# A change to a kernel

A Trainium2 kernel in Tile. Each change is traced through the code before it is run; then its result is given, and at the end why.

## The inputs

From the reference program:

~~~python
D_MODEL = 1024
BATCH = 1
SEQ = 256
DEPTH = 2
CHUNK = 64
N_MEM = 256
D_MIX = D_MODEL
D_GLA = D_MIX // 2
D_SGU = D_MIX - D_GLA
GLA_HEADS = 4
D_QK = D_GLA // 2
GLA_DK = D_QK // GLA_HEADS
GLA_DV = D_GLA // GLA_HEADS
GATE_RANK = 16
GATE_TEMP = 16.0
SGU_GROUPS = 4
SGU_BLOCK = 128
SGU_CH = D_SGU // SGU_GROUPS
XATTN_HEADS = 4
XATTN_DH = D_MODEL // XATTN_HEADS
N_EXPERTS = 16
N_EXPERT_GROUPS = 4
EXPERTS_PER_GROUP = N_EXPERTS // N_EXPERT_GROUPS
TOP_K = 2
D_EXPERT = D_MODEL // 2
DN_ALPHA = (2.0 * DEPTH) ** 0.25
DN_BETA = (8.0 * DEPTH) ** -0.25
LN_EPS = 1e-5
RMS_EPS = 1e-6
D_IN = 2 * D_QK + 2 * D_GLA + GATE_RANK + 2 * D_SGU
N_EVEN = (DEPTH + 1) // 2
N_ODD = DEPTH // 2
HEAD_DIM = 64
NEG = -1e30
BIG = 1e30
NORM_EPS = 1e-6
N_BUCKETS = 32
MAX_DISTANCE = 1024
N_BIAS_HEADS = 8
NSA_HEADS = 8
NSA_KV_HEADS = 2
NSA_GROUP = NSA_HEADS // NSA_KV_HEADS
CMP_LEN = 32
CMP_STRIDE = 16
CMP_HIDDEN = 256
SLC_BLOCK = 64
SLC_TOPN = 16
NSA_WINDOW = 512
NSA_QBLOCK = 128
def setup_inputs(seed=0):
    out = dict(first_inputs(seed))
    for name, value in second_inputs(seed + 1).items():
        if name != "x":
            out[name + "_2"] = value
    return out
def setup_inputs(seed=0):
    import zlib
    import numpy as np
    out = dict(_drawn_inputs(seed))
    spreads = {}
    factors = {'final_norm_2': 2.877,
     'norm_mix_2': 3.256,
     'nsa_pos_k_2': 8.0,
     'mla_q_norm_2': 6.135,
     'mla_kv_norm_2': 6.065,
     'swa_sinks_2': 8.0}
    for name, (base, spread) in spreads.items():
        noise = np.random.default_rng([zlib.crc32(name.encode()), seed]).standard_normal(out[name].shape)
        drawn = base * np.exp(spread * noise) if base else spread * noise
        out[name] = jnp.asarray(drawn.astype(out[name].dtype))
    for name, factor in factors.items():
        out[name] = (out[name] * factor).astype(out[name].dtype)
    return out
~~~

## The kernel

This version passes the check below. Parts that the changes do not touch are left out, as marked.

~~~python
import math
from contextlib import ExitStack
import numpy as np
import concourse.bass as bass
import concourse.tile as tile
from concourse import mybir
from concourse._compat import with_exitstack
FT = mybir.dt.float32
FR = mybir.dt.float32r
BF = mybir.dt.bfloat16
I32 = mybir.dt.int32
AF = mybir.ActivationFunctionType
OP = mybir.AluOpType
AX = mybir.AxisListType
PSUM = bass.MemoryType.PSUM
T = 256
D = 1024
NK = D // 128
E = 16
# ... lines 20 to 51 left out
def kernel_body(ctx: ExitStack, tc: tile.TileContext, a: dict, out: bass.AP, stop=None, skip=0):
    nc = tc.nc
    V, S, G, PE, SP = nc.vector, nc.scalar, nc.gpsimd, nc.tensor, nc.sync
# ... lines 55 to 63 left out
    def t2(name, shape, dt=FT):
        return act.tile(list(shape), dt, name=name, tag="t2", bufs=6)
    def t1(name, shape, dt=FT):
        return act.tile(list(shape), dt, name=name, tag="t1", bufs=6)
    def tiny(name, shape, dt=FT):
        return act.tile(list(shape), dt, name=name, tag="tiny", bufs=12)
    def acc(name, shape=(128, 512)):
        return psum.tile(list(shape), FT, name=name, tag="acc", bufs=4)
    def wk(name, shape=(128, 512)):
        return psum.tile(list(shape), FT, name=name, tag="wk", bufs=3)
    def ov(name, shape=(128, 512)):
        return psum.tile(list(shape), FT, name=name, tag="ov", bufs=1)
# ... lines 76 to 111 left out
        eng.tensor_tensor(lo, src, hi.bitcast(FT), op=OP.subtract)
# ... lines 113 to 122 left out
    def affine(dst, src, scale, bias, eng=None):
# ... lines 124 to 148 left out
    ident = ctile([128, 128], name="ident")
    V.tensor_scalar(ident, jp, 0.0, None, op0=OP.is_equal)
    identr = ctile([128, 128], FR, name="identr")
    V.tensor_copy(identr, ident)
    after = ctile([128, 128], name="after")
    V.tensor_scalar(after, jp, 0.0, None, op0=OP.is_lt)
    V.memset(after[64:128, 0:64], 0.0)
    before = ctile([128, 128], BF, name="before")
    V.tensor_scalar(before, jp, 0.0, None, op0=OP.is_gt)
    flip = ctile([128, 128], name="flip")
    G.iota(flip, pattern=[[1, 128]], base=-127, channel_multiplier=1, allow_small_or_imprecise_dtypes=True)
    V.tensor_scalar(flip, flip, 0.0, None, op0=OP.is_equal)
# ... lines 161 to 172 left out
    slots = ctile([128, 2, 64], name="slots")
    G.iota(slots, pattern=[[0, 2], [1, 64]], base=1, channel_multiplier=0,
           allow_small_or_imprecise_dtypes=True)
    tokid = ctile([128, 1], name="tokid")
    G.iota(tokid, pattern=[[0, 1]], base=0, channel_multiplier=1, allow_small_or_imprecise_dtypes=True)
    zerob = ctile([128, 128], BF, name="zerob")
# ... lines 179 to 190 left out
        for tt in range(2):
# ... lines 192 to 195 left out
        V.tensor_scalar(csn, csn, 1.0, None, op0=OP.add)
        V.reciprocal(csn, csn)
        V.tensor_tensor(cs, csn, col("c", 0, 8), op=OP.mult)
    def tables():
# ... lines 200 to 203 left out
        S.dma_start(rb, bass.AP(tensor=a["rbias"].tensor, offset=a["rbias"].offset, ap=[[0, 128], [E, 2], [1, E]]))
        oh = act.tile([33, 512], FT, name="onehot", tag="t2", bufs=6)
# ... lines 206 to 210 left out
        for n, w in zip(("w_router", "router_w"), raw):
            wr.append(ctile([128, NK, 2 * E], FR, name=n))
            split(wr[-1][:, :, 0:E], wr[-1][:, :, E:2 * E], w)
        vp = wk("vp", (128, 512))
        PE.matmul(vp[0:8, :], tb, oh, start=True, stop=True)
        vr = act.tile([8, 512], FT, name="vr", tag="t2", bufs=6)
        cp(vr, vp[0:8, :])
        S.dma_start(vd, vr)
    def rsqrt(v, n, pre, eps, name="rs"):
        m = tiny(name + "m", [128, n])
        V.tensor_scalar(m, v, pre, eps, op0=OP.mult, op1=OP.add)
        y = tiny(name, [128, n])
        V.tensor_scalar(y.bitcast(I32), m.bitcast(I32), 1, None, op0=OP.arith_shift_right)
        V.tensor_scalar(y.bitcast(I32), y.bitcast(I32), -1.0, 1597463007.0, op0=OP.mult, op1=OP.add)
        V.tensor_scalar(m, m, -0.5, None, op0=OP.mult)
        h = tiny(name + "h", [128, n])
        for _ in range(3):
# ... lines 228 to 235 left out
    def to_T(dst, zs, g, b):
        for q in range(4):
            p = acc("tp", (128, 2, T))
            t = t2("xf", [128, 2, T])
            for j in range(2):
                f = 2 * q + j
                for tt in range(2):
                    PE.transpose(p[:, j, tt * 128:(tt + 1) * 128], zs[tt][:, f * 128:(f + 1) * 128], ident)
# ... lines 244 to 247 left out
    def row_bcast(vec, name):
        t = act.tile([128, D], FT, name=name, tag="b4", bufs=4)
        for q in range(2):
            p = wk("bc", (128, 4, 128))
            for j in range(4):
                PE.transpose(p[:, j, :], vec[:, 4 * q + j:4 * q + j + 1].to_broadcast([128, 128]), ident)
# ... lines 254 to 256 left out
        for tt in range(2):
            SP.dma_start(out[0, tt * 128:(tt + 1) * 128, :], tiles[tt])
    def normalise(x, z, scale, bias, eng):
        for q in range(2):
            s = slice(q * 512, (q + 1) * 512)
            if eng == "S":
                S.activation(z[:, s], x[:, s], AF.Identity, bias=0.0 if bias is None else bias, scale=scale)
            elif bias is None:
                V.tensor_scalar(z[:, s], x[:, s], scale, None, op0=OP.mult)
            else:
                V.tensor_scalar(z[:, s], x[:, s], scale, bias, op0=OP.mult, op1=OP.add)
    def ln_norm(hps, alpha, resid):
        zs = []
        mv = tiny("mv", [128, 2, 2])
        for tt in range(2):
            z = act.tile([128, D], FT, name="z", tag="z", bufs=4)
            st = tiny("st", [128, 2, 6])
            for q in range(2):
                s = slice(q * 512, (q + 1) * 512)
# ... lines 276 to 280 left out
        nb = tiny("nb", [128, 2])
        V.scalar_tensor_tensor(nb, mv[:, :, 0], -1.0, rs, op0=OP.mult, op1=OP.mult)
        for tt in range(2):
# ... lines 284 to 294 left out
    def token_major(zs, l, i, eng=G):
        nonlocal xk
        rows = []
        for j in range(2):
            t = act.tile([128, D], FT, name="lnrow", tag="b4", bufs=4)
            src = a["ln_rows"]
            S.dma_start(t, bass.AP(tensor=src.tensor, offset=src.offset + ((3 * l + i) * 2 + j) * D, ap=[[0, 128], [1, D]]))
            rows.append(t)
        xk = []
        for tt in range(2):
            t = act.tile([128, D], FT, name="xtok", tag="xtok", bufs=2)
# ... lines 306 to 308 left out
    def three(out, lhs, rhs, first, last, **kw):
        for i, (x, y) in enumerate(((0, 0), (0, 1), (1, 0))):
            PE.matmul(out, lhs[x], rhs[y], start=first and i == 0, stop=last and i == 2, **kw)
    def out_proj(o, name, *idx):
        h = [[acc("h") for _ in range(2)] for _ in range(2)]
        for q in range(2):
            for k, wh, wl in cut(name, *idx, cuts=CUT512, i=q):
                for tt in range(2):
                    ts = slice(tt * 128, (tt + 1) * 128)
                    three(h[tt][q], (o[0][:, k, ts], o[1][:, k, ts]), (wh, wl), k == 0, k == NK - 1)
        return h
    def lane(name, shape=(128, 512)):
        turn[2] += 1
        return (wk if turn[2] % 4 else ov)(name, shape)
    def proj_T(w, blocks, src, emit, bank=lane):
        ps = [bank("pj", (128, 2, T)) for _ in range(0, len(blocks), 2)]
        for k, wh, wl in w:
            for j, c in enumerate(blocks):
                cs_ = slice(c, c + 128)
                three(ps[j // 2][:, j % 2, :], (wh[:, cs_], wl[:, cs_]), (src[0][:, k, :], src[1][:, k, :]),
                      k == 0 and j % 2 == 0, k == NK - 1, skip_group_check=True)
        for i, p in enumerate(ps):
            n = min(2, len(blocks) - 2 * i)
            emit(2 * i, n, p[:, :n, :])
    def to(dst, scale=None):
        def emit(j, n, p):
            if scale is None:
                cp(dst[:, j:j + n, :], p)
            else:
                S.activation(dst[:, j:j + n, :], p, AF.Copy, scale=scale)
        return emit
    def proj(w, c0, c1, src, name="pr", bank=lane):
        ps = [bank(name) for _ in range(2)]
        for k, wh, wl in w:
            for tt in range(2):
                ts = slice(tt * 128, (tt + 1) * 128)
                three(ps[tt][:, :c1 - c0], (src[0][:, k, ts], src[1][:, k, ts]), (wh[:, c0:c1], wl[:, c0:c1]),
                      k == 0, k == NK - 1)
        return ps
    def select_top2(p, weigh, name):
        n = 2 * E
        cmp = t1("cmp", [128, 2 * E * 4])
        eq = t1("eq", [128, 2 * E * 4])
        pe = p.rearrange("p t (g e) -> p (t g) e", e=4)
        a0 = pe[:, :, :, None].to_broadcast([128, 8, 4, 4])
        a1 = pe[:, :, None, :].to_broadcast([128, 8, 4, 4])
        c4 = cmp.rearrange("p (g e f) -> p g e f", e=4, f=4)
        e4 = eq.rearrange("p (g e f) -> p g e f", e=4, f=4)
        lo = lower4[:, None, :, :].to_broadcast([128, 8, 4, 4])
        V.tensor_tensor(c4, a1, a0, op=OP.is_gt)
        V.tensor_tensor(e4, a1, a0, op=OP.is_equal)
        V.tensor_tensor(e4, e4, lo, op=OP.mult)
        V.tensor_tensor(c4, c4, e4, op=OP.add)
        rank = tiny("rank", [128, n])
        V.tensor_reduce(rank, cmp.rearrange("p (g f) -> p g f", f=4), axis=AX.X, op=OP.add)
        sel = tiny("sel", [128, n])
        V.tensor_scalar(sel, rank, 2.0, None, op0=OP.is_lt)
        pf = p.rearrange("p t e -> p (t e)")
        sp = tiny("spv", [128, n])
        V.tensor_tensor(sp, sel, pf, op=OP.mult)
        gs = tiny("gs", [128, 8])
        V.tensor_reduce(gs, sp.rearrange("p (g f) -> p g f", f=4), axis=AX.X, op=OP.add)
        g3 = gs.rearrange("p (t g) -> p t g", g=4)
        b0 = g3[:, :, :, None].to_broadcast([128, 2, 4, 4])
        b1 = g3[:, :, None, :].to_broadcast([128, 2, 4, 4])
        gc = tiny("gc", [128, 32])
        ge = tiny("ge", [128, 32])
        gc4 = gc.rearrange("p (t g f) -> p t g f", g=4, f=4)
        ge4 = ge.rearrange("p (t g f) -> p t g f", g=4, f=4)
        lo2 = lower4[:, None, :, :].to_broadcast([128, 2, 4, 4])
        V.tensor_tensor(gc4, b1, b0, op=OP.is_gt)
        V.tensor_tensor(ge4, b1, b0, op=OP.is_equal)
        V.tensor_tensor(ge4, ge4, lo2, op=OP.mult)
        V.tensor_tensor(gc4, gc4, ge4, op=OP.add)
        gr = tiny("gr", [128, 8])
        V.tensor_reduce(gr, gc.rearrange("p (g f) -> p g f", f=4), axis=AX.X, op=OP.add)
        V.tensor_scalar(gr, gr, 1.0, None, op0=OP.is_lt)
        m = tiny("m", [128, 2, E])
        V.tensor_tensor(m.rearrange("p t (g e) -> p (t g) e", e=4), sel.rearrange("p (g e) -> p g e", e=4),
                        gr[:, :, None].to_broadcast([128, 8, 4]), op=OP.mult)
        gate = act.tile([128, 2, E], FT, name="gate", tag="gate", bufs=1)
        V.tensor_tensor(gate, m, weigh, op=OP.mult)
        sm = tiny("gsum", [128, 2])
        V.tensor_reduce(sm, gate, axis=AX.X, op=OP.add)
        V.reciprocal(sm, sm)
        V.tensor_tensor(gate, gate, sm[:, :, None].to_broadcast([128, 2, E]), op=OP.mult)
        return m, gate
    def moe(second, zs, hT, g, b, names, l, between=lambda: None):
        zh, zl = pair("yz", (128, 2, D))
        for tt in range(2):
            V.tensor_copy(zh[:, tt, :], zs[tt])
            G.tensor_tensor(zl[:, tt, :], zs[tt], zh[:, tt, :].bitcast(FT), op=OP.subtract)
        lt = wk("lt", (2 * E, T))
        for k in range(NK):
            for i in range(2):
                PE.matmul(lt, wr[int(second)][:, k, :], hT[i][:, k, :], start=k == 0 and i == 0,
                          stop=k == NK - 1 and i == 1)
        lts = t1("lts", [2 * E, T])
        V.tensor_copy(lts, lt)
        lg = wk("lg", (128, 2, E))
        for tt in range(2):
            PE.matmul(lg[:, tt, :], lts[:, tt * 128:(tt + 1) * 128], twice, start=True, stop=True)
        between()
        p = tiny("prob", [128, 2, E])
        if second:
            aff = tiny("aff", [128, 2, E])
            S.activation(aff, lg, AF.Exp, scale=-1.0)
            V.tensor_scalar(aff, aff, 1.0, None, op0=OP.add)
            V.reciprocal(aff, aff)
            V.tensor_tensor(p, aff, rb[:, 1:2, :].to_broadcast([128, 2, E]), op=OP.add)
            m, gate = select_top2(p, aff, "b")
        else:
            V.tensor_tensor(p, lg, rb[:, 0:1, :].to_broadcast([128, 2, E]), op=OP.add)
            mx = tiny("mx", [128, 2])
            V.tensor_reduce(mx, p, axis=AX.X, op=OP.max)
            V.tensor_tensor(p, p, mx[:, :, None].to_broadcast([128, 2, E]), op=OP.subtract)
# ... lines 425 to 427 left out
            V.tensor_tensor(p, p, mx[:, :, None].to_broadcast([128, 2, E]), op=OP.mult)
            m, gate = select_top2(p, p, "a")
        mb = act.tile([128, 2, E], BF, name="mb", tag="mb", bufs=1)
        V.tensor_copy(mb, m)
        pp = wk("pos", (128, 3, E))
# ... lines 433 to 436 left out
        PE.matmul(pp[:, 2, :], onesb, mb[:, 1, :], start=False, stop=True)
        posm = act.tile([128, 2, E], FT, name="posm", tag="posm", bufs=1)
        V.scalar_tensor_tensor(posm, pp[:, 0:2, :], 1.0, m, op0=OP.add, op1=OP.mult)
        cnt = act.tile([1, E], I32, name="cnt", tag="cnt", bufs=2)
        V.tensor_copy(cnt, pp[0:1, 2, :])
        y = [[acc("y") for _ in range(2)] for _ in range(2)]
        for tt in range(2):
            for c in range(2):
                PE.matmul(y[tt][c], zerob, zerob[:, None, :].to_broadcast([128, 4, 128]), start=True, stop=False, skip_group_check=True)
        def choose(e0, n, pos):
            sel = t2("sel", [128, 2, n * 64], FR)
            for tt in range(2):
                V.tensor_tensor(sel[:, tt, :].rearrange("p (e s) -> p e s", e=n),
                                slots[:, 0:1, :].to_broadcast([128, n, 64]),
                                pos[:, tt, e0:e0 + n, None].to_broadcast([128, n, 64]), op=OP.is_equal)
            return sel
        def gather(sel, xg, w, f0, bank):
            per = 512 // w
            ps = bank("xg", (128, per, w))
            for j in range(per):
                fs = slice((f0 + j) * 128, (f0 + j + 1) * 128)
                for i, z in enumerate((zh, zh, zl, zl)):
                    PE.matmul(ps[:, j, :], z[:, i % 2, fs], sel[:, i % 2, :], start=i == 0, stop=i == 3)
            turn[0] += 1
# ... lines 461 to 509 stand in the diff
                for i in range(2):
                    for c in range(2):
# ... lines 512 to 546 stand in the diff
            return act.tile([128, NK, 256], FT, name="xg", tag="xh" if i % 2 else "xl", bufs=1)
        xg = slots_of(0)
        for f0 in (0, 2):
            gather(sel, xg, 256, f0, wk)
# ... lines 551 to 557 stand in the diff
            ws = (expert(names[0], l, e), expert(names[1], l, e), expert(names[2], l, e, n=D))
            if i == 2 and e + 2 < E:
                nsel = choose(e + 2, 4, posm)
                nxg = slots_of(e // 4 + 1)
# ... lines 562 to 582 stand in the diff
        wa2 = act.tile([17, 256], FT, name="wa2", tag="wa2", bufs=1)
        S.dma_start(wa2, a["w_a2"][:, l])
        wsT = act.tile([128, 4, 128], FT, name="wsT", tag="wsT", bufs=1)
        S.dma_start(wsT, a["w_s"][:, l])
        V.memset(wsT[64:128, :, 0:64], 0.0)
        tm = t2("tm", [128, 4, 128])
        S.dma_start(tm.rearrange("p a b -> p (a b)"),
                    bass.AP(tensor=a["b_s"].tensor, offset=a["b_s"].offset + 512 * l, ap=[[0, 128], [1, 512]]))
        rw = acc("rw", (128, 4, 128))
        PE.matmul(rw.rearrange("p a b -> p (a b)"), onesf, wsT.rearrange("p g t -> p (g t)"),
                  start=True, stop=True)
        for gi in range(4):
            V.scalar_tensor_tensor(tm[:, gi, :], rw[:, gi, :], col(f"sgu_b{l}", gi), tm[:, gi, :],
                                   op0=OP.mult, op1=OP.add)
        yT = pair("y")
        def wi(i):
            return cut("w_in", l, cuts=IN_CUTS, i=i)
        kt = t2("kt", [128, 2, 256])
        at_ = t1("at", [128, 2, 16])
        for tt, p in enumerate(proj(wi(0), 0, 272, xT, "kp")):
            V.tensor_copy(at_[:, tt, :], p[:, 256:272])
            V.tensor_copy(kt[:, tt, :], p[:, :256])
        pa = acc("pal", (16, T))
        for tt in range(2):
            PE.transpose(pa[:, tt * 128:(tt + 1) * 128], at_[:, tt, :], ident)
        al = t1("al", [17, T])
# ... lines 609 to 611 left out
        for tt in range(2):
            PE.matmul(zp[:, tt, :], al[:, tt * 128:(tt + 1) * 128], wa2, start=True, stop=True)
        lg = t2("lgz", [128, 2, 256])
        S.activation(lg, zp, AF.Abs)
        S.activation(lg, lg, AF.Exp, scale=-1.0)
        S.activation(lg, lg, AF.Ln, bias=1.0)
        V.scalar_tensor_tensor(lg, zp, 0.0, lg, op0=OP.min, op1=OP.subtract)
        qT = t2("qT", [128, 2, T])
        proj_T(wi(1), (0, 128), xT, to(qT, 0.125))
        dp, db = acc("dp", (128, 2, 256)), acc("db", (128, 2, 4))
        for tt in range(2):
# ... lines 623 to 626 left out
        ex = t2("ex", [128, 2, 256])
        S.activation(ex, dp, AF.Exp, scale=1.0 / 16)
        eb = tiny("eb", [128, 2, 2, 2])
        S.activation(eb.rearrange("p t j c -> p t (j c)"), db, AF.Exp, scale=1.0 / 16)
        V.tensor_tensor(ex, kt, ex, op=OP.mult)
        kd = ex
        vt = b4("vt", [128, 2, 512])
        for tt, p in enumerate(proj(wi(2), 0, 512, xT, "vp")):
# ... lines 635 to 637 left out
        for c in range(4):
# ... lines 639 to 644 left out
            sn = t1("state", [128, 2, 128])
# ... lines 646 to 652 left out
            if c == 0:
                op = [acc("o", (128, 2, 2, 128)) for _ in range(2)]
# ... lines 655 to 662 left out
        vs = [t2("vs", [128, 4, 128]) for _ in range(2)]
        st6 = t1("st6", [128, 8, 6])
        mv = tiny("mv4", [128, 8, 2])
        for tt in range(2):
# ... lines 667 to 672 left out
        for tt in range(2):
            for gi in range(4):
                i = 4 * tt + gi
                V.tensor_scalar(vs[tt][:, gi, :], vs[tt][:, gi, :], mv[:, i, 0:1], rs[:, i:i + 1],
                                op0=OP.subtract, op1=OP.mult)
        rp = proj(wi(4), 0, 512, xT, "rp")
        for tt in range(2):
            mp = wk("mp", (128, 4, 128))
            for gi in range(4):
                PE.matmul(mp[:, gi, :], vs[tt][:, gi, :], wsT[:, gi, :], start=True, stop=True)
# ... lines 683 to 685 left out
        ss = tiny("ss", [128, 8])
        for tt in range(2):
            sq = t1("sq", [128, 128])
# ... lines 689 to 691 left out
        V.tensor_scalar(rs, rs, 0.5, None, op0=OP.mult)
        for tt in range(2):
            sr = t2("sr", [128, 512])
            S.activation(sr, rp[tt], AF.Tanh, scale=0.5)
            V.scalar_tensor_tensor(sr, sr, 1.0, rp[tt], op0=OP.add, op1=OP.mult)
            yg = t2("yg", [128, 4, 128])
# ... lines 698 to 700 left out
            tp = acc("ytp", (128, 4, 128))
            for h in range(4):
                PE.transpose(tp[:, h, :], yg[:, h, :], ident)
            for h in range(4):
                V.tensor_scalar(yg[:, h, :], tp[:, h, :], col(f"gla_g{l}", h), None, op0=OP.mult)
            ts = slice(tt * 128, (tt + 1) * 128)
# ... lines 707 to 710 left out
        for tt in range(2):
            ts = slice(tt * 128, (tt + 1) * 128)
# ... lines 713 to 721 left out
    def memory():
        memT = b8("memh", dt=FR), b8("meml", dt=FR)
        load_pair(*memT, a["memT"])
        return memT
    def mem_kv(l, kT=None):
# ... lines 727 to 730 left out
        vm = b8("vm", (128, 2, D))
# ... lines 732 to 740 left out
        fill()
        for q in range(2):
            for tt, p in enumerate(proj(cut("wv_x", l, cuts=CUT512, i=q), 0, 512, memT, "vmp")):
                cp(vm[:, tt, q * 512:(q + 1) * 512], p)
        return kT, vm
    def xattn(l, kT, vm):
        qT = []
        oT = pair("yx")
        def scores(h):
            ps = wk("s", (128, 2, T))
            for tt in range(2):
                for j in range(2):
                    PE.matmul(ps[:, tt, :], qT[2 * h + j][:, tt * 128:(tt + 1) * 128], kT[:, 2 * h + j, :],
                              start=j == 0, stop=j == 1)
            mx = tiny("mxx", [128, 2])
            V.tensor_reduce(mx, ps, axis=AX.X, op=OP.max)
            V.tensor_scalar(mx, mx, -1.0 / 16, None, op0=OP.mult)
            p = t2("p", [128, 2, T])
            sm = tiny("smx", [128, 2])
            for tt in range(2):
                S.activation(p[:, tt, :], ps[:, tt, :], AF.Exp, bias=mx[:, tt:tt + 1], scale=1.0 / 16,
# ... lines 762 to 766 left out
        def values(h, p):
            tp = wk("pt", (128, 2, T))
            for mt in range(2):
                for tt in range(2):
                    PE.transpose(tp[:, mt, tt * 128:(tt + 1) * 128], p[:, tt, mt * 128:(mt + 1) * 128], ident)
            pT = t2("pT", [128, 2, T])
            cp(pT, tp)
            po = wk("po", (128, 2, T))
# ... lines 775 to 779 left out
        ps = []
        for q in range(2):
# ... lines 782 to 784 left out
            ps += [scores(2 * q), scores(2 * q + 1)]
        for h in range(4):
            values(h, ps[h])
# ... lines 788 to 791 left out
    def ada_cut(l, n, pe):
        p = None
        if pe:
            p = ov("ap", (128, 128))
        else:
            s = act.tile([128, 512], FT, name="as", tag="as", bufs=1)
        for k0, t in units("ada_w", l, chunk=n * CW):
            for i in range(t.shape[1]):
                k = k0 + i
                ck = cs[:, k:k + 1]
                if pe:
                    for c in range(4):
                        PE.matmul(p[c * 32:(c + 1) * 32, :], ck.to_broadcast([128, 32]), t[:, i, c * 128:(c + 1) * 128],
                                  start=k == 0, stop=k == NK - 1)
# ... lines 806 to 809 left out
        if not pe:
            yield
            p = ov("ap", (128, 128))
# ... lines 813 to 817 left out
        p = ov("at", (128, 128))
        PE.transpose(p, r, ident)
# ... lines 820 to 826 left out
    def fill(n=1, pe=False):
        for _ in range(n):
            advance()
            while pe and cuts_open:
                advance()
            g = ada_cut(*cuts_left.pop(0), pe)
            next(g)
            cuts_open.append(g)
# ... lines 835 to 848 left out
        for tt in range(2):
# ... lines 850 to 859 left out
        for tt in range(2):
# ... lines 861 to 866 left out
        for tt in range(2):
# ... lines 868 to 892 left out
        S.dma_start(tabs, bass.AP(tensor=a["tabs"].tensor, offset=a["tabs"].offset, ap=[[0, 128], [33, 8], [1, 33]]))
# ... lines 894 to 897 left out
        for tt in range(2):
# ... lines 899 to 912 left out
    class Attend:
# ... lines 914 to 916 left out
        def scores(self):
# ... lines 918 to 921 left out
            for i, h in enumerate(heads):
                ps = wk("as")
# ... lines 924 to 947 left out
        def values(self):
            ss, sm = self.ss, self.sm
            for i, h in enumerate(self.heads):
                for tt, cs_ in PART:
                    V.tensor_scalar(ss[:, i, cs_], ss[:, i, cs_], sm[:, i, tt:tt + 1], None, op0=OP.mult)
                tp = wk("atp", (128, 3, 128))
# ... lines 954 to 956 left out
                pT = t2("apT", [128, 384])
                cp(pT, tp.rearrange("p a b -> p (a b)"))
                o = self.po(h)
                PE.matmul(o, self.vfun(h, 0), pT[:, 0:256], start=self.start, stop=False, skip_group_check=True)
                PE.matmul(o[:, 128:256], self.vfun(h, 1), pT[:, 256:384], start=False, stop=self.stop,
                          skip_group_check=True)
    def attend(jobs, ahead=2):
        wait = []
# ... lines 965 to 971 left out
    def half(t, h, *rest):
        s = (h % 2) * 64
        return t[(slice(s, s + 64),) + rest]
    def dup_copy(dst, ps):
        for kv in range(2):
            for c in range(2):
                cp(dst[c * 64:c * 64 + 64, kv, :], ps[kv * 64:kv * 64 + 64, :])
    def even_mixer(hT, vd):
        bc = act.tile([128, 2, 8, 15], FT, name="bc", tag="t1", bufs=6)
        bias = hankel(vd, bc)
        posk = act.tile([128, 2, 2, 16], FT, name="pos", tag="pos", bufs=1)
        S.dma_start(posk, a["nsa_pos"])
        cw2 = act.tile([128, 2, 2, 64], FT, name="cw2", tag="wsT", bufs=1)
# ... lines 985 to 988 left out
        win = [t2("win", [128, 16, 32]) for _ in range(2)]
        for w in win:
            V.memset(w[:, :, 30:32], 0.0)
        ksd, kwd = t2("ksd", [128, 2, T]), t2("kwd", [128, 2, T])
        def emit(j, n, p):
            for m in range(2):
# ... lines 995 to 997 left out
                for kv in range(2):
                    for par in range(2):
                        base = p[kv * 64:kv * 64 + 64, m, par:par + 1]
                        src = bass.AP(tensor=base.tensor, offset=base.offset,
                                      ap=[list(base.ap[0]), [2, 16], [16, 15]])
                        V.tensor_tensor(win[m][par * 64:par * 64 + 64, :, kv * 15:kv * 15 + 15], src,
                                        posk[par * 64:par * 64 + 64, m, par, :, None].to_broadcast([64, 16, 15]),
# ... lines 1005 to 1008 left out
        fill()
        cmpd = act.tile([128, 2, 15], FT, name="kcmp", tag="kcmp", bufs=1)
        vcmp = act.tile([15, 2, 64], FT, name="vcmp", tag="t1", bufs=6)
        for i, name in enumerate(("ck_w1", "cv_w1")):
# ... lines 1013 to 1017 left out
            part = t1("part", [128, 256])
# ... lines 1019 to 1038 left out
        fill()
        vsv, vwv = t1("vsv", [128, 2, 128]), t1("vwv", [128, 2, 128])
        gt = act.tile([128, 2, 8, 3], FT, name="gt", tag="gt", bufs=1)
        for tt, p in enumerate(proj(wi(2), 0, 280, hT, "vwp")):
            S.activation(gt[:, tt].rearrange("p h c -> p (h c)"), p[:, 256:280], AF.Exp, scale=-1.0)
            S.activation(vsv[:, tt, :], p[:, 0:128], AF.Copy)
            S.activation(vwv[:, tt, :], p[:, 128:256], AF.Copy)
        V.tensor_scalar(gt, gt, 1.0, None, op0=OP.add)
# ... lines 1047 to 1051 left out
        V.tensor_scalar(late, tokid, 30.5, None, op0=OP.is_gt)
        V.tensor_scalar(gc[:, :, 0], gc[:, :, 0], late, None, op0=OP.mult)
        oT = pair("ye")
        po = [acc("poA", (128, 2, T)) for _ in range(2)]
        def po_of(h):
            return po[h // 4][(h % 2) * 64:(h % 2) * 64 + 64, (h % 4) // 2, :]
        cps = [wk("cs", (128, 8, 16)) for _ in range(2)]
        for h in range(8):
            for tt in range(2):
                PE.matmul(cps[h % 2][:, (h // 2) * 2 + tt, 0:15], half(qa, h, h // 2, slice(tt * 128, tt * 128 + 128)),
                          half(cmpd, h, h // 4, slice(None)), start=True, stop=True)
        sc = t1("cmps", [128, 8, 2, 15])
# ... lines 1064 to 1066 left out
        cm = tiny("cmm", [128, 8, 2])
        V.tensor_reduce(cm, sc, axis=AX.X, op=OP.max)
        V.tensor_tensor(sc, sc, cm[:, :, :, None].to_broadcast([128, 8, 2, 15]), op=OP.subtract)
        S.activation(sc, sc, AF.Exp)
        V.tensor_reduce(cm, sc, axis=AX.X, op=OP.add)
        V.reciprocal(cm, cm)
        V.tensor_tensor(cm, cm, gc, op=OP.mult)
        V.tensor_tensor(sc, sc, cm[:, :, :, None].to_broadcast([128, 8, 2, 15]), op=OP.mult)
        for h0 in range(0, 8, 2):
            tp = wk("ctp", (15, 2, T))
            for i in range(2):
                for tt in range(2):
                    PE.transpose(tp[:, i, tt * 128:(tt + 1) * 128], sc[:, h0 + i, tt, :], ident)
            pT = t2("cpT", [15, 2, T])
            cp(pT, tp)
            for i in range(2):
                PE.matmul(po_of(h0 + i), vcmp[:, (h0 + i) // 4, :], pT[:, i, :], start=(h0 + i) % 4 < 2, stop=False,
                          skip_group_check=True)
        def branch(br, kd, vv):
            return [Attend([h0, h0 + 1], lambda h: [(half(qa, h, h // 2), half(kd, h, h // 4))],
                           lambda h, s: vv[:, s, (h // 4) * 64:(h // 4) * 64 + 64],
                           lambda h: bias[:, h, :],
                           lambda hs: gt[:, :, hs[0]:hs[-1] + 1, br].rearrange("p t h -> p h t"),
# ... lines 1090 to 1097 left out
        for tt, p in enumerate(proj(wi(5), 0, 512, hT, "vbp", acc)):
            cp(vb[:, tt, :], p)
        fill()
        po2 = [acc("poB", (128, 2, T)) for _ in range(2)]
# ... lines 1102 to 1108 left out
    def odd_mixer(hT, vd):
        bias = hankel(vd)
        near = act.tile([128, 128], FT, name="near", tag="t1", bufs=6)
        V.tensor_scalar(near, jp, 0.0, NEG, op0=OP.is_le, op1=OP.mult)
        V.tensor_tensor(bias[:, :, 0:128], bias[:, :, 0:128], near[:, None, :].to_broadcast([128, 8, 128]),
                        op=OP.add)
        rope = act.tile([128, 2, T], FT, name="rope", tag="t2", bufs=6)
# ... lines 1116 to 1120 left out
        cqT = t2("cqT", [128, 2, T])
        ckT = t1("ckT", [128, T])
        for tt, p in enumerate(proj(wi(0), 0, 384, hT, "cp")):
            r1 = rms_rows(p[:, 0:256], 256)
            r2 = rms_rows(p[:, 256:384], 128)
            cn = t2("cn", [128, 384])
            V.tensor_scalar(cn[:, 0:256], p[:, 0:256], r1, None, op0=OP.mult)
            V.tensor_scalar(cn[:, 256:384], p[:, 256:384], r2, None, op0=OP.mult)
            tp = wk("cnt", (128, 3, 128))
            for j in range(3):
                PE.transpose(tp[:, j, :], cn[:, j * 128:(j + 1) * 128], ident)
            ts = slice(tt * 128, tt * 128 + 128)
            for j in range(2):
                V.tensor_scalar(cqT[:, j, ts], tp[:, j, :], col("qn", j), None, op0=OP.mult)
            V.tensor_scalar(ckT[:, ts], tp[:, 2, :], col("kvn"), None, op0=OP.mult)
        fill()
        qd = b4("qd", [128, 4, T])
        proj_T(wi(1), (0, 128, 256, 384), hT, to(qd, 0.125))
        def rotate(dst, pa, pb):
            ta = t2("ra", [128, 2, T])
# ... lines 1141 to 1143 left out
        kr = t1("kr", [128, T])
        kdd = t2("kdd", [128, 2, T])
        def emit(j, n, p):
            ta = t2("ra", [64, 2, T])
# ... lines 1148 to 1153 left out
        vdv = t1("vdv", [128, 2, 128])
        for tt, p in enumerate(proj(wi(3), 0, 128, hT, "vdp")):
            cp(vdv[:, tt, :], p[:, :128])
        fill()
# ... lines 1158 to 1161 left out
        qr = t2("qr", [128, 2, T])
        for j0 in range(0, 4, 2):
            p = wk("qnp", (128, 2, T))
# ... lines 1165 to 1168 left out
            S.activation(qn[:, j0:j0 + 2, :], p, AF.Copy, scale=sc)
            p = wk("knp", (128, 2, T))
# ... lines 1171 to 1173 left out
        for j in range(2):
            pab = [wk("qrp", (128, 256)) for _ in range(2)]
# ... lines 1176 to 1180 left out
        V.tensor_scalar(qr, qr, sc, None, op0=OP.mult)
        vm = b4("vml", [128, 2, 512])
        for tt in range(2):
            p = wk("vmp")
            PE.matmul(p, ckT[:, tt * 128:(tt + 1) * 128], w[2][:, 512:1024], start=True, stop=True)
            cp(vm[:, tt, :], p)
        causal = act.tile([128, T], FT, name="causal", tag="t1", bufs=6)
        V.memset(causal[:, 0:128], 0.0)
        V.tensor_scalar(causal[:, 128:256], jp, 0.0, NEG, op0=OP.is_gt, op1=OP.mult)
        oT = pair("yo")
        fill()
        po = [acc("poC", (128, 2, T)) for _ in range(2)]
        attend([Attend([h0, h0 + 1], lambda h: [(qn[:, h, :], kn[:, h, :]), (half(qr, h, h // 2), half(kr, h))],
                       lambda h, s: vm[:, s, h * 128:(h + 1) * 128], lambda h: causal, None,
                       lambda h: po[h // 2][:, h % 2, :], True, True) for h0 in range(0, 4, 2)])
        for i in range(2):
            split(oT[0][:, 2 * i:2 * i + 2, :], oT[1][:, 2 * i:2 * i + 2, :], po[i], V)
        po2 = [acc("poD", (128, 2, T)) for _ in range(2)]
        attend([Attend([h0, h0 + 1], lambda h: [(half(qd, h, h // 2), half(kdd, h, h // 4))],
                       lambda h, s: vdv[:, s, (h // 4) * 64:(h // 4) * 64 + 64], lambda h: bias[:, h, :], None,
                       lambda h: po2[h // 4][(h % 2) * 64:(h % 2) * 64 + 64, (h % 4) // 2, :], True, True, pad=pad)
                for h0 in range(0, 8, 2)])
        for i in range(2):
            split(oT[0][:, 4 + 2 * i:6 + 2 * i, :], oT[1][:, 4 + 2 * i:6 + 2 * i, :], po2[i], V)
        return out_proj(oT, "od_w_out")
    def at(s, tiles=None):
        if stop == s:
            dump(tiles or xk)
        return stop == s
    if skip:
        setup()
        list(tables())
# ... lines 1213 to 1219 stand in the diff
        residual_ln(h, l, 0)
        if at(f"mix{l}"):
            return
        h = xattn(l, kT, vm)
        fill(2, True)
        zs = residual_ln(h, l, 1, late=True)
        if stop == f"xattn{l}":
            token_major(zs, l, 1)
        if at(f"xattn{l}"):
            return
        g, b = lncol(l, 1)
        def between():
            fill(2, True)
            token_major(zs, l, 1)
        y = moe(False, zs, xT, g, b, ("w_gate", "w_up", "w_down"), l, between)
        if l + 1 < DEPTH:
            memT, kT = memory(), keys()
            mem_k(l + 1, kT, 0, memT)
        residual_ln(y, l, 2, last=l == DEPTH - 1)
        if at(f"moe{l}"):
            return
    for l in range(DEPTH):
        if skip > 2 + l:
            fill(9)
            continue
        fill(2, True)
# ... lines 1246 to 1249 left out
        if l == 0:
            fill(2, True)
# ... lines 1252 to 1256 left out
        def between():
            nonlocal gB
            if l == 0:
                fill(2, True)
# ... lines 1261 to 1267 left out
    for tt in range(2):
        z = act.tile([128, D], FT, name="z", tag="z", bufs=4)
        for q in range(2):
            s = slice(q * 512, (q + 1) * 512)
# ... lines 1272 to 1297 left out
def _pads():
    o = np.zeros((128, 2, 2, 2, 33), np.float32)
    for i, w in enumerate((512, 128)):
# ... lines 1301 to 1306 left out
def layout(v):
# ... lines 1308 to 1310 left out
    o["x"] = x.reshape(2, 128, D)
    o["xT"] = _lay(x.T, [(0, T)]).reshape(128, NK, T)
    o["memT"] = _lay(v["mem"][0].T, [(0, T)]).reshape(128, NK, T)
# ... lines 1314 to 1322 left out
    o["w_router"] = _lay(v["w_router"], [(0, E)]).reshape(128, NK, E)
    o["router_w"] = _lay(v["router_w_2"], [(0, E)]).reshape(128, NK, E)
    o["rbias"] = np.stack([v["b_router"], v["router_b_2"]])
    for n, m in (("w_gate", "w_gate"), ("w_up", "w_up"), ("w_down", "w_down"),
# ... lines 1327 to 1329 left out
        o[n] = w.reshape(2, E, k, 128, w.shape[3]).transpose(0, 1, 3, 2, 4).reshape(2, E, 128, CW)
    o["ada_w"] = _lays(v["ada_w_2"], ADA_CUTS)
    w = v["ev_w_in_2"][0]
    at = np.cumsum([0, 512, 128, 128, 128, 128, 128, 128, 24, 512, 512, 512])
# ... lines 1334 to 1339 left out
    pos = [v[n][0].reshape(16, 2, 64).transpose(2, 1, 0) for n in ("nsa_pos_k_2", "nsa_pos_v_2")]
    pos = np.stack(pos, 1)
    o["nsa_pos"] = np.concatenate([pos, pos], 0)
# ... lines 1343 to 1373 left out
def build(arrays, stop=None, skip=0):
# ... lines 1375 to 1381 left out
    out = nc.dram_tensor("out_0_dram", [1, T, D], FT, kind="ExternalOutput").ap()
# ... lines 1383 to 1391 left out
~~~

## The check

Each version is built for the chip and then run in the instruction-level simulator with its race detector on. The run must end, and the outputs must be finite and agree with the reference within bounds. A version can fail by a data race, a semaphore race, a deadlock, NaN or inf, wrong values, a read of memory that it has not written, or a refusal by the build. The simulator fills memory that was never written with NaN and refuses most reads of bytes that still belong to an earlier tile. Tile gives a tile its slot at its first write; tiles of one tag take their slots in the order in which the code first writes them, while other ready work may be reordered; a deadlock over slots is found when the kernel is built.

## Change 1, to the kernel above

~~~diff
--- before.py
+++ after.py
@@ -461,86 +461,86 @@
             for j in range(per):
                 f = f0 + j
                 affine(xg[:, f, :], ps[:, j, :], g[:, f:f + 1], b[:, f:f + 1], "SV"[turn[0] % 2])
-        def front(hs, xs, ws, bank, half_way=lambda: None):
-            gu = bank("gu", (128, 2, 256))
+        def front(hs, xs, ws, bank, w=64, half_way=lambda: None):
+            n = 4 * w
+            gu = bank("gu", (128, 2, n))
             for i in range(2):
                 for k in range(NK):
-                    for c in range(2):
-                        PE.matmul(gu[c * 64:(c + 1) * 64, i, :], xs[:, k, :],
-                                  ws[i][k][:, c * 256:(c + 1) * 256], start=k == 0, stop=k == NK - 1)
+                    for c in range(128 // w):
+                        PE.matmul(gu[c * w:(c + 1) * w, i, :], xs[:, k, :], ws[i][k][:, c * n:(c + 1) * n],
+                                  start=k == 0, stop=k == NK - 1)
                     if i == 0 and k == 3:
                         half_way()
             S.activation(hs, gu[:, 0, :], AF.Silu)
             V.tensor_tensor(hs, hs, gu[:, 1, :], op=OP.mult)
-        def turned(hp, hs, bank):
-            tp = bank("ht", (128, 2, 128))
-            for j in range(2):
+        def turned(hp, hs, bank, w=64):
+            n = w // 32
+            tp = bank("ht", (128, n, 128))
+            for j in range(n):
                 PE.transpose(tp[:, j, :], hs[:, j * 128:(j + 1) * 128], ident)
             S.activation(hp, tp, AF.Copy)
-        def down(hp, wd, bank):
-            dn = bank("dn")
+        def down(hp, wd, bank, w=64):
+            m, n = w // 32, 8 * w
+            dn = bank("dn", (128, n))
             for k in range(4):
-                lhs = hp[:, k % 2, (k // 2) * 64:(k // 2) * 64 + 64]
-                for c in range(2):
-                    PE.matmul(dn[c * 64:(c + 1) * 64, :], lhs, wd[k][:, c * 512:(c + 1) * 512], start=k == 0,
-                              stop=k == 3)
+                lhs = hp[:, k % m, (k // m) * w:(k // m + 1) * w]
+                for c in range(128 // w):
+                    PE.matmul(dn[c * w:(c + 1) * w, :], lhs, wd[k][:, c * n:(c + 1) * n], start=k == 0, stop=k == 3)
             return dn
-        def slot_map(e):
-            one = t1("one", [128, 2, 128])
+        def slot_map(pos, e, w=64, bank=wk, room=None):
+            one, pt, wc = room or (t1("one", [128, 2, 128]), t1("pmap", [128, 2, 128], FR), tiny("wcol", [128, 1]))
             for tt in range(2):
-                V.tensor_scalar(one[:, tt, :], slots.rearrange("p a b -> p (a b)"), posm[:, tt, e:e + 1], None,
-                                op0=OP.is_equal)
-            tp = wk("pt", (128, 3, 128))
+                V.tensor_scalar(one[:, tt, :].rearrange("p (c s) -> p c s", s=w),
+                                slots[:, 0:1, 0:w].to_broadcast([128, 128 // w, w]), pos[tt], None, op0=OP.is_equal)
+            tp = bank("pt", (128, 3, 128))
             for tt in range(2):
                 PE.transpose(tp[:, tt, :], one[:, tt, :], ident)
             for tt in range(2):
                 PE.matmul(tp[:, 2, 0:1], one[:, tt, :], gate[:, tt, e:e + 1], start=tt == 0, stop=tt == 1)
-            pt = t1("pmap", [128, 2, 128], FR)
             V.tensor_copy(pt, tp[:, 0:2, :])
-            w = tiny("wcol", [128, 1])
-            V.tensor_copy(w, tp[:, 2, 0:1])
-            return pt, w
-        def finish(dn, w):
-            d = [t2("ds", [128, 512], FR) for _ in range(2)]
-            S.activation(d[0], dn, AF.Copy, scale=w)
-            V.scalar_tensor_tensor(d[1], dn, w, d[0].bitcast(FT), op0=OP.mult, op1=OP.subtract)
+            V.tensor_copy(wc, tp[:, 2, 0:1])
+            return pt, wc
+        def finish(dn, wc, d=None):
+            d = d or [t2("ds", [128, 512], FR) for _ in range(2)]
+            S.activation(d[0], dn, AF.Copy, scale=wc)
+            V.scalar_tensor_tensor(d[1], dn, wc, d[0].bitcast(FT), op0=OP.mult, op1=OP.subtract)
             return d
-        def scatter(pt, d):
+        def scatter(pt, d, w=64):
+            n = 8 * w
             for tt in range(2):
                 for i in range(2):
-                    for c in range(2):
-                        s = slice(c * 64, c * 64 + 64)
-                        PE.matmul(y[tt][c], pt[s, tt, :], d[i][s, :], start=False, stop=False,
+                    for c in range(128 // w):
+                        s = slice(c * w, (c + 1) * w)
+                        o = c * n % 512
+                        PE.matmul(y[tt][c * n // 512][:, o:o + n], pt[s, tt, :], d[i][s, :], start=False, stop=False,
                                   skip_group_check=True)
-        ovx, ovy = (act.tile([128, D], FT, name="ovs", tag="z", bufs=4) for _ in range(2))
-        def overflow(e, j, ws):
-            xo = ovx[:, 0:512].rearrange("p (f s) -> p f s", f=NK)
-            pw = ovx[:, 512:768].rearrange("p (a b) -> p a b", a=2)
-            hs, hp = ovx[:, 768:1024], ovy[:, 0:256].rearrange("p (a b) -> p a b", a=2)
-            pt = ovy[:, 256:512].rearrange("p (a b) -> p a b", a=2)
-            ds = ovy[:, 512:1024]
+        ovd = act.tile([128, 2, 512], FR, name="ovd", tag="z", bufs=4)
+        ovm = (act.tile([128, 2, 128], FT, name="ovo", tag="as", bufs=1),
+               act.tile([128, 2, 128], FR, name="ovp", tag="wsT", bufs=1),
+               act.tile([128, 1], FT, name="ovw", tag="ovw", bufs=1))
+        LEVELS = ((64, 32), (96, 64), (160, 64), (224, 32))
+        def overflow(e, level, ws, xo, hs, hp):
+            base, w = LEVELS[level]
+            full = xo, hs, hp
+            xo, hs, hp = xo[:, :, 0:w], hs[:, 0:4 * w], hp[:, 0:w // 32, :]
+            pj = act.tile([128, 2], FT, name="posj", tag="posj", bufs=1)
+            V.tensor_scalar(pj, posm[:, :, e], -float(base), None, op0=OP.add)
             sel = act.tile([128, 2, 64], FR, name="selo", tag="selo", bufs=1)
-            pj = act.tile([128, 2], FT, name="posj", tag="posj", bufs=1)
-            V.tensor_scalar(pj, posm[:, :, e], -64.0 * j, None, op0=OP.add)
-            for tt in range(2):
-                V.tensor_scalar(sel[:, tt, :], slots[:, 0, :], pj[:, tt:tt + 1], None, op0=OP.is_equal)
-                V.tensor_scalar(pw[:, tt, :], slots.rearrange("p a b -> p (a b)"), pj[:, tt:tt + 1],
-                                gate[:, tt, e:e + 1], op0=OP.is_equal, op1=OP.mult)
-            gather(sel, xo, 64, 0, ov)
-            front(hs, xo, ws, ov)
-            turned(hp, hs, ov)
-            tp = ov("pto", (128, 2, 128))
-            for tt in range(2):
-                PE.transpose(tp[:, tt, :], pw[:, tt, :], ident)
-            V.tensor_copy(pt, tp)
-            S.activation(ds, down(hp, ws[2], ov), AF.Copy)
-            for tt in range(2):
-                for c in range(2):
-                    PE.matmul(y[tt][c], pt[c * 64:(c + 1) * 64, tt, :], ds[c * 64:(c + 1) * 64, :],
-                              start=False, stop=False, skip_group_check=True)
-            if j < 3:
-                with tc.If(counts[e] > 64 * (j + 1)):
-                    overflow(e, j + 1, ws)
+            V.tensor_tensor(sel[:, :, 0:w], slots[:, :, 0:w], pj[:, :, None].to_broadcast([128, 2, w]), op=OP.is_equal)
+            ps = ov("xo", (128, NK, w))
+            for f in range(NK):
+                for i, z in enumerate((zh, zh, zl, zl)):
+                    PE.matmul(ps[:, f, :], z[:, i % 2, f * 128:(f + 1) * 128], sel[:, i % 2, 0:w], start=i == 0,
+                              stop=i == 3)
+            V.tensor_tensor(xo, ps, g[:, 0:NK, None].to_broadcast([128, NK, w]), op=OP.mult)
+            V.tensor_tensor(xo, xo, b[:, 0:NK, None].to_broadcast([128, NK, w]), op=OP.add)
+            front(hs, xo, ws, ov, w)
+            pt, wc = slot_map([pj[:, tt:tt + 1] for tt in range(2)], e, w, ov, ovm)
+            turned(hp, hs, ov, w)
+            scatter(pt, finish(down(hp, ws[2], ov, w), wc, [ovd[:, i, 0:8 * w] for i in range(2)]), w)
+            if level < 3:
+                with tc.If(counts[e] > LEVELS[level + 1][0]):
+                    overflow(e, level + 1, ws, *full)
         counts = {}
         sel = choose(0, 4, posm)
         def slots_of(i):
@@ -551,7 +551,9 @@
         def rest():
             for f0 in (4, 6):
                 gather(sel, xg, 256, f0, wk)
-        maps = slot_map(0)
+        def mapped(e):
+            return slot_map([posm[:, tt, e:e + 1] for tt in range(2)], e)
+        maps = mapped(0)
         late, back_ = [], None
         for e in range(E):
             i = e % 4
@@ -562,21 +564,22 @@
                 for f0 in range(0, NK, 2):
                     late.append(lambda f0=f0, s_=nsel, x_=nxg: gather(s_, x_, 256, f0, wk))
             hs, hp = t1("hs", [128, 256]), t1("hp", [128, 2, 128])
-            front(hs, xg[:, :, i * 64:(i + 1) * 64], ws, wk, (lambda: None) if e else rest)
+            xs = xg[:, :, i * 64:(i + 1) * 64]
+            front(hs, xs, ws, wk, half_way=(lambda: None) if e else rest)
             if back_:
                 scatter(*back_)
             turned(hp, hs, wk)
             for _ in range(2):
                 if late:
                     late.pop(0)()
-            nmaps = slot_map(e + 1) if e + 1 < E else None
+            nmaps = mapped(e + 1) if e + 1 < E else None
             back_ = (maps[0], finish(down(hp, ws[2], wk), maps[1]))
             maps = nmaps
             if i == 3 and e + 1 < E:
                 sel, xg = nsel, nxg
             counts[e] = nc.values_load(cnt[0:1, e:e + 1], min_val=0, max_val=T)
             with tc.If(counts[e] > 64):
-                overflow(e, 1, ws)
+                overflow(e, 0, ws, xs, hs, hp)
         scatter(*back_)
         return y
     def first_mixer(l):
@@ -1213,7 +1216,7 @@
     kT = None
     for l in range(DEPTH):
         if skip > l:
-            fill(5 + 4 * l)
+            fill(5)
             continue
         h = first_mixer(l)
         kT, vm = mem_kv(l, kT)
~~~

### Trace

1. The hunks in order.
- `front`, `turned`, `down`, `scatter` gain a width `w`; PSUM shapes and partition groups now follow `w`.
- `slot_map` takes `pos`, `w`, `bank`, `room`; `finish` takes `d`.
- `ovx`, `ovy` (tag "z") give way to `ovd` (tag "z", FR) and `ovm` (tags "as", "wsT", "ovw").
- `overflow` uses `LEVELS`, reuses `xs`, `hs`, `hp`, gathers into `ov("xo")`, and calls the shared helpers on tag "ov".
- `mapped(e)` wraps `slot_map`; the main loop passes `xs, hs, hp`.
- `fill(5 + 4 * l)` becomes `fill(5)` under `skip > l`.

2. Does `w=64` reproduce the main path? `front`: n=256, c in 0..1. `turned`: n=2. `down`: m=2, n=512, `hp[:, k % 2, (k // 2)*64:...]`. `scatter`: n=512, o=0, `y[tt][c][:, 0:512]`. `slot_map`: `slots[:, 0:1, 0:64]` broadcast to [128, 2, 64] holds 1..64 twice, as the flattened `slots` did. All four match the old values.

3. Do the levels cover every position? `posm` runs 1..count, at most 256. Main: 1..64. Level 0: 65..96, level 1: 97..160, level 2: 161..224, level 3: 225..256. The guards are count > 64, 96, 160, 224, each the base of the level entered. With 512 assignments over 16 experts the mean is 32, so whether any level runs depends on the data; all are built. Unrouted tokens have `posm`=0, so `pj` is negative and matches no slot.

4. Layout at `w=32`. `front`: n=128, `gu[32c:32c+32, i, :]` holds slot s and hidden 128c+j. `hs[:, 0:128]` is transposed once: `hp[j, 0, 32c+s]`. `down`: m=1, n=256, `lhs = hp[:, 0, 32k:32k+32]` is hidden block k against `wd[k]`; `dn[32c+s, :]` holds columns 256c..256c+255. `one[:, tt, :]` repeats slots 1..32 four times, so `pt` rows 32c+s and `wc` match `dn`. `scatter` targets: c=0 `y[tt][0][:, 0:256]`, c=1 `y[tt][0][:, 256:512]`, c=2 `y[tt][1][:, 0:256]`, c=3 `y[tt][1][:, 256:512]`. Every column lands in its place.

5. Accumulation bits. In `gu`, each c is its own quadrant. `start=True` at i=1 clears bits and leaves the finished i=0 data; the Trainium skill, "PSUM — Partial Sum Buffer", says a first matmul clears bits and not data. In `xo` each f group of four completes before the next starts; [128, 8, 64] fp32 is 2 KiB, one bank. In `tp`, the transposes finish before the `tp[:, 2, 0:1]` group. The `y` banks get only `start=False` after the zero matmul, so adds continue.

6. The single "ov" slot. Order: `xo` (last read by the multiply into `xo`), `gu` (read by Silu and the multiply), `pt` (two copies), `ht` (Copy into `hp`), `dn` (read in `finish`). Each tile's readers need nothing from a later "ov" tile, so no cycle forms.

7. Reuse of `xs`, `hs`, `hp`. At the `If`, the main `front` has consumed `xs`, `turned` has consumed `hs`, `down` has consumed `hp`; Tile orders the overwrites after those reads. The delayed `scatter(*back_)` reads `maps[0]` and `ds`, neither touched. Other experts use other 64-column slices of `xg`. At e=3, `xg` is rebound to `nxg`, but `xs` was sliced beforehand from the old tile. `nxg` sits on the other tag of "xh"/"xl". One question stays: the old tile now lives to the end of e=3's `If`, and its tag is next written at e=6, which is later.

8. Who writes the new tiles before reading? `ovm[0]` by the `tensor_scalar`, `ovm[1]` and `ovm[2]` by the copies, `ovd[:, i, 0:8w]` by `finish`, `sel[:, :, 0:w]` by the compare; reads use the same ranges. At w=32, `hs[:, 0:128]` and `hp[:, 0:1, :]` are written and read alike. Sizes: `ovd` is 4 KiB like "z"; `ovm[0]` 1 KiB under the 2 KiB "as"; `ovm[1]` 1 KiB under 2 KiB "wsT"; "ovw" adds 4 bytes before padding.

9. Slot sharing on "as". `ada_cut` with `pe` false allocates `s` on "as", bufs=1, and yields with it open. If such a cut were open across `moe`, `ovm[0]` would need the slot first and a deadlock would follow. In the printed paths `fill(2, True)` precedes or sits inside `between()`, and `while pe and cuts_open: advance()` drains open cuts; later cuts have `pe` true and allocate no `s`. For the second half with l=1, `between` fills only at l==0, and `advance` and the lines before that `moe` call are left out. The "wsT" tenants (`wsT`, `cw2`) end within their mixers. Tag "z" now carries one overflow tile instead of two.

10. The `scatter` at w=32 on PSUM banks. `pt[s, tt, :]` and `d[i][s, :]` start at partition 32c. The Trainium skill, "TensorE: Matmul & The Clock Gate", states that the row tile follows the operands' start partition and that such matmuls run concurrently. Issue sequence for tt=0, i=0: row tile 0 into bank `y[0][0]`, row tile 32 into bank `y[0][0]`, row tile 64 into `y[0][1]`, row tile 96 into `y[0][1]`. All write 128 output partitions. So consecutive matmuls c=0 and c=1 are different row tiles writing the same bank and quadrants, at disjoint columns. The Trainium skill, "PSUM — Partial Sum Buffer", says different row tiles cannot access one bank together, that software must synchronise them, and that a different address in the bank still collides. Tile gives two TensorE instructions queue order only, which does not cover row tiles. At w=64, row tile 0 always writes `y[tt][0]` and row tile 64 `y[tt][1]`, so each bank had one row tile; the new width breaks that. No printed line places a wait between c=0 and c=1. This is a bank conflict in levels 0 and 3.

11. Does it execute? Level 0 is entered whenever some expert exceeds 64 tokens in any of four MoE layers. Group-limited top-2 routing with a bias makes skew plausible, but the counts cannot be formed from the printed inputs. A static check of the conflict would meet it regardless.

12. Remaining legality. The scatter at w=32 has FR operands with K=32 at partitions 0/32/64/96, which are allowed tile starts. The gather's FR moving operand has 32 columns. The VectorE multiply has one PSUM input. `fill(5)` runs only with `skip > 0`, not in the checked run.

13. Weighing. Indices, coverage, bits and first writes close in steps 2 to 8. The fault of step 10 is in the printed lines and arises each time level 0 or 3 runs; it ranks first, reported as a PSUM bank conflict or possibly refused at build. The "as" deadlock rests on unseen lines and ranks below. A pass needs no expert above 64 tokens or the conflict going unflagged. The forecast is a data race.

Verdict before the run: it fails with a data race (chance of passing: 40 in 100).

### Result

The version failed with a data race.

~~~text
PsumBankConflict: PSUM bank conflict (core 0): PE WRITE(y_27511) and the earlier PE WRITE(y_27511) both use PSUM bank 0, partitions 0-31, and nothing orders them: the earlier instruction is PE instruction #6715 and engine PE is only synchronized with PE instructions through #6714. PSUM collision: two Tensor Engine matmuls from different row tiles (stationary operands at SBUF partitions 0 and 32, tiling mode 32x128) write the same PSUM bank quadrant (partitions 0-127 and 0-127) without ordering. The PE array runs different row tiles of one tiling mode concurrently; on trn2 this is NRT error 1004 (PSUM_COLLISION) at 4 or more fp32 columns per matmul and silently wrong sums at 1-2 columns.
Prior Instruction I-35465 :  PE Matmult wait:S[Activation_49]>=1326 out=[dt.float32@y_27511_set:[[512, 128], [1, 256]]] in=[dt.float32r@ovd_27519_set:[[1024, 32], [1, 256]], dt.float32r@ovp_27521_set:[[256, 32], [1, 128]]] start_tensor_calc=False stop_tensor_calc=False tile_size=(32, 128) tile_position=(0, 0) 
Current Instruction I-35466 :  PE Matmult out=[dt.float32@y_27511_set+256:[[512, 128], [1, 256]]] in=[dt.float32r@ovd_27519_set+32768:[[1024, 32], [1, 256]], dt.float32r@ovp_27521_set+8192:[[256, 32], [1, 128]]] start_tensor_calc=False stop_tensor_calc=False tile_size=(32, 128) tile_position=(32, 0) 
~~~

## Trying a fix

Step 10 found this: the two `PE WRITE(y_27511)` are `scatter` with `w=32`, `c=0` and `c=1`, at SBUF partitions 0 and 32. The repair can leave each `y` bank one row tile: two 512-column halves, starting at partitions 0 and 64, keep the 32-slot levels.

~~~diff
--- before.py
+++ after.py
@@ -481,10 +481,10 @@
             S.activation(hp, tp, AF.Copy)
         def down(hp, wd, bank, w=64):
-            m, n = w // 32, 8 * w
-            dn = bank("dn", (128, n))
+            m = w // 32
+            dn = bank("dn")
             for k in range(4):
                 lhs = hp[:, k % m, (k // m) * w:(k // m + 1) * w]
-                for c in range(128 // w):
-                    PE.matmul(dn[c * w:(c + 1) * w, :], lhs, wd[k][:, c * n:(c + 1) * n], start=k == 0, stop=k == 3)
+                for c in range(2):
+                    PE.matmul(dn[c * 64:c * 64 + w, :], lhs, wd[k][:, c * 512:(c + 1) * 512], start=k == 0, stop=k == 3)
             return dn
         def slot_map(pos, e, w=64, bank=wk, room=None):
@@ -501,17 +501,17 @@
             V.tensor_copy(wc, tp[:, 2, 0:1])
             return pt, wc
-        def finish(dn, wc, d=None):
+        def finish(dn, wc, d=None, w=64):
             d = d or [t2("ds", [128, 512], FR) for _ in range(2)]
-            S.activation(d[0], dn, AF.Copy, scale=wc)
-            V.scalar_tensor_tensor(d[1], dn, wc, d[0].bitcast(FT), op0=OP.mult, op1=OP.subtract)
+            for s in (slice(0, 128),) if w == 64 else (slice(0, w), slice(64, 64 + w)):
+                S.activation(d[0][s, :], dn[s, :], AF.Copy, scale=wc[s, :])
+                V.scalar_tensor_tensor(d[1][s, :], dn[s, :], wc[s, :], d[0][s, :].bitcast(FT), op0=OP.mult,
+                                       op1=OP.subtract)
             return d
         def scatter(pt, d, w=64):
-            n = 8 * w
             for tt in range(2):
                 for i in range(2):
-                    for c in range(128 // w):
-                        s = slice(c * w, (c + 1) * w)
-                        o = c * n % 512
-                        PE.matmul(y[tt][c * n // 512][:, o:o + n], pt[s, tt, :], d[i][s, :], start=False, stop=False,
+                    for c in range(2):
+                        s = slice(c * 64, c * 64 + w)
+                        PE.matmul(y[tt][c], pt[s, tt, :], d[i][s, :], start=False, stop=False,
                                   skip_group_check=True)
         ovd = act.tile([128, 2, 512], FR, name="ovd", tag="z", bufs=4)
@@ -538,5 +538,5 @@
             pt, wc = slot_map([pj[:, tt:tt + 1] for tt in range(2)], e, w, ov, ovm)
             turned(hp, hs, ov, w)
-            scatter(pt, finish(down(hp, ws[2], ov, w), wc, [ovd[:, i, 0:8 * w] for i in range(2)]), w)
+            scatter(pt, finish(down(hp, ws[2], ov, w), wc, [ovd[:, i, :] for i in range(2)], w), w)
             if level < 3:
                 with tc.If(counts[e] > LEVELS[level + 1][0]):
~~~

At `w=32`, `dn`, `ovd`, `pt` and `wc` are used only at partitions 0-31 and 64-95, where `one` already repeats slots 1..32. Row tile 0 writes only `y[tt][0]`, row tile 64 only `y[tt][1]`. `dn` and each half of `ovd` stay at 2 KiB per partition, and no unwritten row is read. The build already succeeded, so a slot deadlock is unlikely. A conflict between the 32-row and 64-row modes, or a later fault, remains possible; a pass is likely. Chance of passing: 82 in 100.

The patched version passed the check.

The pass confirms that the halves at partitions 0 and 64 clear the conflict and that the 32-row and 64-row scatters are accepted together; the patched version was not run on a chip. This cures the fault and gives up the four-way split of `down` and `scatter` at `w=32`. The forecast's "`dn` ... stay at 2 KiB" is false of the tile at `w=32`: `bank("dn", (128, n))` asked for 1 KiB there, and the patch asks for 2 KiB; its slot, one whole bank, did not grow. `pt` and `wc` are still written on all 128 partitions.

## Why change 1 failed

The Trainium skill, "PSUM — Partial Sum Buffer", gives the rule: different row tiles must not access one bank together, and software must order them. Before the change each bank `y[tt][c]` took 64-row matmuls only from row tile `c * 64`. A chip would be harmed whenever a 32-wide level runs: each matmul writes 256 columns, far above the 4 at which the message gives NRT error 1004.

The trace in hindsight. Step 10 decided it. One phrase of step 5 is loose: "each c is its own quadrant" holds only at `w=32`, since at `w=64` each c covers two quadrants; its conclusion stands, because no two groups that are open at once share a quadrant: the `i=0` group of each c is complete before the `i=1` group starts. Step 2 writes "All four" of five helpers; all five keep their old values at `w=64`. The result settles step 11: a 32-wide level was reached (tile size 32x128, 256 columns), likely level 0. It also settles step 9, which rested on left-out `advance` and the second-half lines: the build found no deadlock over "as", and the patched version keeps `ovm` on that tag. Step 7 rested on the loop lines around `xg`, which are printed in the kernel and the diff; the patched version keeps that reuse.

To carry over. When a change narrows the partition slices of matmul operands, list for consecutive matmuls the operand start partition and the output bank; two different row tiles of one tiling mode writing one bank and quadrant with nothing to order them collide even at disjoint columns.
